# A change to a kernel

A Trainium2 kernel in raw Bass. Each change is traced through the code before it is run; then its result is given, and at the end why.

## The inputs

From the reference program:

~~~python
D_MODEL = 1024
BATCH = 1
SEQ = 1024
DEPTH = 1
N_MIXERS = 2
N_META = 16
CHUNK = 64
FRONT_PAD = CHUNK - N_META
MLSTM_HEADS = 4
MLSTM_DQK = 128
MLSTM_DV = 256
GLA_HEADS = 4
GLA_DK = 128
GLA_DV = 256
GLA_GATE_RANK = 16
GLA_TAU = 16.0
N_GROUPS = 4
EXPERTS_PER_GROUP = 8
N_EXPERTS = N_GROUPS * EXPERTS_PER_GROUP
TOP_K = 2
D_EXPERT = 512
MOE_BLOCK = 128
DEEPNORM_ALPHA = (2.0 * DEPTH) ** 0.25
DEEPNORM_BETA = (8.0 * DEPTH) ** -0.25
LN_EPS = 1e-5
NEG = -1e30
kernel_name = "hybrid_mlstm_gla_hier_moe_deepnorm"
~~~

The reference program's inputs, by name, type and shape:

~~~text
x: float32 [1, 1024, 1024]
meta_tokens: float32 [16, 1024]
l0_w_in: float32 [1024, 3080]
l0_b_gates: float32 [8]
l0_head_norm_w: float32 [1024]
l0_w_out: float32 [1024, 1024]
l0_ln1_g: float32 [1024]
l0_ln1_b: float32 [1024]
l0_w_group: float32 [1024, 4]
l0_b_group: float32 [4]
l0_w_router: float32 [1024, 32]
l0_b_router: float32 [32]
l0_w_gate: float32 [32, 1024, 512]
l0_w_up: float32 [32, 1024, 512]
l0_w_down: float32 [32, 512, 1024]
l0_ln2_g: float32 [1024]
l0_ln2_b: float32 [1024]
l1_w_in: float32 [1024, 3088]
l1_w_gate_up: float32 [16, 512]
l1_b_gate: float32 [512]
l1_head_norm_w: float32 [1024]
l1_w_out: float32 [1024, 1024]
l1_ln1_g: float32 [1024]
l1_ln1_b: float32 [1024]
l1_w_group: float32 [1024, 4]
l1_b_group: float32 [4]
l1_w_router: float32 [1024, 32]
l1_b_router: float32 [32]
l1_w_gate: float32 [32, 1024, 512]
l1_w_up: float32 [32, 1024, 512]
l1_w_down: float32 [32, 512, 1024]
l1_ln2_g: float32 [1024]
l1_ln2_b: float32 [1024]
~~~

## The kernel

This version passes the check below. Parts that the changes do not touch are left out, as marked.

~~~python
import concourse.bass as bass
from concourse import mybir
F32 = mybir.dt.float32
F32R = mybir.dt.float32r
BF16 = mybir.dt.bfloat16
I32 = mybir.dt.int32
U32 = mybir.dt.uint32
ALU = mybir.AluOpType
ACT = mybir.ActivationFunctionType
AX = mybir.AxisListType.X
P = 128
D = 1024
KC = D // P
NMETA = 16
T = 1040
L = 116
NT = 9
TP = L * NT
H = 4
DQ = 128
DV = 256
QSCALE = DQ ** -0.5
ALPHA = 2.0 ** 0.25
EPS = 1e-5
NEG = -1e30
GROUPS = 4
PER_GROUP = 8
NE = 32
FE = 512
FC = FE // P
PIECE = 4096
EXTRA = 16
ITEMS = NE + EXTRA
OUT_ROWS = T - NMETA
NF = OUT_ROWS // P
def wait(eng, sem, value):
    if isinstance(value, int) and value <= 0:
        return
    eng.wait_ge(sem, value)
def rows_of(eng, c):
    if isinstance(c, int):
        return slice(c * L, c * L + L)
    return bass.ds(eng.snap(c * L), L)
def build(nc, hcat, w_in, b_gates, head_norm_w, w_out, ln1_g, ln1_b, w_group, b_group, w_router,
          b_router, w_gate, w_up, w_down, ln2_g, ln2_b, out):
    dma_ok = nc.allow_non_contiguous_dma(reason="small parameter vectors and gate columns")
    dma_ok.__enter__()
    proj = nc.dram_tensor("proj", (TP, 3072), F32).ap()
    h1_dram = nc.dram_tensor("h1_rows", (TP, D), F32).ap()
    ys = nc.dram_tensor("expert_rows", (2 * T, D), F32).ap()
    wts_dram = nc.dram_tensor("pair_weights", (TP, 2), F32).ap()
    base = (nc.sbuf_base + 63) // 64 * 64
    cursor = [base]
    def at(name, shape, dt=F32):
        n = 1
        for s in shape[1:]:
            n *= s
        t = nc.alloc_sbuf_tensor_at(name, list(shape), dt, offset=cursor[0])
        cursor[0] += (n * (2 if dt == BF16 else 4) + 31) // 32 * 32
        assert cursor[0] <= nc.sbuf_usable_end, (name, cursor[0])
        return t
    stream_base = cursor[0]
    raw = [at(f"raw{s}", [P, PIECE]) for s in range(3)]
# ... lines 64 to 66 left out
    ident = at("ident", [P, P])
# ... lines 68 to 95 left out
    lg = at("lg", [P, NT, GROUPS + NE])
# ... lines 97 to 120 left out
    ew = at("ew", [P, H * L])
    sw = at("sw", [P, H * L])
    num = at("num", [P, H, DV + 1])
    cst = at("cst", [P, H, DV + 1])
    gt = at("gt", [P, H, DV])
    gated = at("gated", [P, H, DV])
    ohi = at("ohi", [P, KC, L], F32R)
    olo = at("olo", [P, KC, L], F32R)
    z1 = at("z1", [P, D])
    h1t = at("h1t", [P, D])
    h1T = at("h1T", [P, KC, L])
    g1 = at("g1", [P, D])
    b1 = at("b1", [P, D])
    wgr = at("wgr", [P, KC, GROUPS + NE])
    bgr = at("bgr", [P, GROUPS + NE])
    bst = at("bst", [P, H, 6])
    bmv = at("bmv", [P, H, 2])
    ep = at("ep", [P, 8, H])
    lst = at("lst", [P, 2, 6])
    lmv = at("lmv", [P, 4])
    cursor[0] = region
    route_base = cursor[0]
# ... lines 143 to 151 left out
    yt = [at(f"yt{i}", [P, D]) for i in range(2)]
    tix = [at(f"tix{i}", [P, 1], I32) for i in range(2)]
    dix = [at(f"dix{i}", [P, 1], I32) for i in range(2)]
    cursor[0] = route_base
    KN = 2 * NT
# ... lines 157 to 190 left out
    fmv = at("fmv", [P, 4])
    assert cursor[0] <= stream_end
    ps = [nc.alloc_psum_tensor(f"bank{i}", [P, 512], F32) for i in range(8)]
    S = {}
    def sem(name):
        if name not in S:
            S[name] = nc.alloc_semaphore(name)
        return S[name]
# ... lines 199 to 213 left out
    N = {n: sem(n) for n in names}
    def piece_src(g):
        w, c = (w_in, (4, 0, 1, 2, 3, 5)[g]) if g < 6 else (w_out, g - 6)
        return w[:, c * 512:(c + 1) * 512].rearrange("(p k) n -> p k n", k=KC)
    def landed_count(g):
        return 16 * (g // 3 + (g % 3 > 0))
# ... lines 220 to 223 left out
    def rows_load(eng, dst, src, s):
        eng.dma_start(dst[0:112], src[0:112]).then_inc(s, 16)
        eng.dma_start(dst[112:L], src[112:L]).then_inc(s, 16)
# ... lines 227 to 229 left out
    def _(sp):
        def load_piece(g):
            wait(sp, N["lo_done"], 2 * (g - 2))
            sp.dma_start(raw[g % 3][:].rearrange("p (k n) -> p k n", k=KC), piece_src(g)).then_inc(raw_landed[g % 3], 16)
        def load_expert(j, e, k):
            g_slot = (G0 + k) % 3
            wait(sp, N["lo_done"], j * 6 + 2 * (G0 + k - 2))
            src = (gate_w, up_w, down_w)[k]
            sp.dma_start(raw[g_slot][:], src[e, :, :] if isinstance(e, int) else src[bass.ds(e, 1), :, :].rearrange("e p n -> p (e n)")).then_inc(raw_landed[g_slot], 16)
        def load_x(n):
            wait(sp, N["xT_mm"], 2 * (n - 1))
            sp.dma_start(xt[n % 2][0:112, :], hcat[n * L:n * L + 112, :]).then_inc(xt_landed[n % 2], 16)
            sp.dma_start(xt[n % 2][112:L, :], hcat[n * L + 112:(n + 1) * L, :]).then_inc(xt_landed[n % 2], 16)
# ... lines 243 to 260 left out
        sp.wait_ge(N["gate_exp"], 1)
        sp.dma_start(g1[:], vec(ln1_g, P)).then_inc(N["params"], 16)
        sp.dma_start(b1[:], vec(ln1_b, P)).then_inc(N["params"], 16)
        sp.dma_start(wgr[:, :, 0:GROUPS], w_group.rearrange("(p k) n -> p k n", k=KC)).then_inc(N["params"], 16)
        sp.dma_start(wgr[:, :, GROUPS:], w_router.rearrange("(p k) n -> p k n", k=KC)).then_inc(N["params"], 16)
        sp.dma_start(bgr[:, 0:GROUPS], vec(b_group, P)).then_inc(N["params"], 16)
        sp.dma_start(bgr[:, GROUPS:], vec(b_router, P)).then_inc(N["params"], 16)
        def load_residual(c):
            rows = rows_of(sp, c)
            wait(sp, N["z_done"], c * 2)
            rows_load(sp, hres[0:L, :], hcat[rows, :], N["h_in"])
# ... lines 272 to 313 left out
    def _(pool):
# ... lines 315 to 333 left out
        def store(u, s, col):
            wait(pool, N["bank_free"], u + 4)
            n = s[1]
            pool.dma_start(proj[n * L:(n + 1) * L, col], stage[s[0]][0:L, :]).then_inc(N["stored"], 16)
            wait(pool, N["stored"], u * 16 + 16)
            pool.sem_inc(N["stage_free"], 1)
        for n in range(NT):
            store(n, (n % 3, n), slice(4 * 512, 5 * 512))
        with pool.Fori(0, 2) as i:
            for pos in range(2 * NT):
                store(i * 18 + (NT + pos), (pos % 3, pos % NT), bass.ds(pool.snap(i * 1024 + 512 * (pos // NT)), 512))
# ... lines 345 to 347 left out
        g.memset(vext[:, :, DV:DV + 1], 1.0).then_inc(N["ones_ready"], 1)
        def front(c):
            wait(pool, N["qk_in"], c * 32 + 32)
            wait(pool, N["t_mm"], c * 3)
            wait(pool, N["u_mm"], c * 4)
            cc = bass.ds(c, 1) if not isinstance(c, int) else slice(c, c + 1)
            wint = gexp[0:L, 0, cc, :].rearrange("p n h -> p (n h)").unsqueeze(2).to_broadcast([L, H, DQ])
            wsc = gexp[0:L, 2, cc, :].rearrange("p n h -> p (n h)").unsqueeze(2).to_broadcast([L, H, DQ])
            g.tensor_tensor(qs[0:L], qk[0:L, 0], wint, ALU.mult).then_inc(N["qs_done"], 1)
            g.tensor_tensor(ks[0:L], qk[0:L, 1], wsc, ALU.mult).then_inc(N["qs_done"], 1)
        def back(c):
            rows = rows_of(pool, c)
            wait(pool, N["ln_done"], c + 1)
            wait(pool, N["h1_stored"], c * 16)
            wait(pool, N["ht_mm"], c * 2)
            g.tensor_tensor(h1t[0:L, :], z1[0:L, :], g1[0:L, :], ALU.mult)
            pool.drain()
            g.tensor_tensor(h1t[0:L, :], h1t[0:L, :], b1[0:L, :], ALU.add).then_inc(N["h1_done"], 1)
            wait(pool, N["h1_done"], c + 1)
            pool.dma_start(h1_dram[rows, :], h1t[0:L, :]).then_inc(N["h1_stored"], 16)
        pool.wait_ge(N["params"], 16 * 9)
        front(0)
        front(1)
        front(2)
        back(0)
        with pool.Fori(2, NT - 1) as i:
            front(i + 1)
            back(i - 1)
        back(NT - 2)
        back(NT - 1)
        pool.wait_ge(N["lg_done"], NT)
        pool.wait_ge(N["h1_stored"], 16 * NT)
        g.iota(r_iota[:].bitcast(I32), [[1, P]], base=0, channel_multiplier=0)
        g.iota(r_thr[:].bitcast(I32), [[P, 8]], base=P, channel_multiplier=0)
        g.iota(r_kn[0:L, 0, :].rearrange("p (k n) -> p k n", k=2).bitcast(I32), [[1, 2], [2 * L, NT]], base=1, channel_multiplier=2)
        pool.drain()
        g.tensor_copy(r_iota[:], r_iota[:].bitcast(I32))
        g.tensor_copy(r_thr[:], r_thr[:].bitcast(I32))
        g.tensor_copy(r_kn[0:L, 1, :], r_kn[0:L, 0, :].bitcast(I32))
        g.memset(r_kn[0:L, 2, :], 1.0)
        pool.drain()
# ... lines 389 to 398 left out
        def gather(j, b):
            jj = slice(j, j + 1) if isinstance(j, int) else bass.ds(j, 1)
            wait(pool, gathered[b], (j - b) * 8)
            g.tensor_copy(tix[b][:], tokrow[:, jj])
            pool.drain()
            wait(pool, N["xgT_mm"], (j - 1) * 2 if not isinstance(j, int) or j > 1 else 0)
            pool.sem_inc(N["pool_passed"], 1)
            g.indirect_dma_start(xg[b][:], None, h1_dram[0:T, :], bass.IndirectOffsetOnAxis(tix[b][:].bitcast(U32), 0),
                                 bounds_check=last_token, oob_is_err=False).then_inc(gathered[b], 16)
        def scatter(j, b):
            jj = slice(j, j + 1) if isinstance(j, int) else bass.ds(j, 1)
            wait(pool, scattered[b], (j - b) * 8)
            g.tensor_copy(dix[b][:], dstrow[:, jj])
            pool.drain()
            wait(pool, N["y_cp"], j * 2 + 2)
            pool.sem_inc(N["pool_passed"], 1)
            g.indirect_dma_start(ys[0:2 * T, :], bass.IndirectOffsetOnAxis(dix[b][:].bitcast(U32), 0), yt[b][:], None,
                                 bounds_check=last_row, oob_is_err=False).then_inc(scattered[b], 16)
# ... lines 417 to 443 left out
    def _(act):
# ... lines 445 to 462 left out
        def x_hi(n):
            for q in (2 * n, 2 * n + 1):
                half = q % 2
                act.wait_ge(N["xT_mm"], q + 1)
                a.activation(xhi[:, 4 * half:4 * half + 4, n * L:(n + 1) * L], ps[4 + q % 4][:, 0:4 * L].rearrange("p (k t) -> p k t", k=4), ACT.Copy).then_inc(N["x_hi"], 1)
        def evac(u, s, func):
            wait(act, N["blk_mm"], u + 1)
            wait(act, N["stage_free"], u + 1)
            a.activation(stage[s][0:L, :], ps[s][0:L, :], func).then_inc(N["bank_free"], 1)
# ... lines 472 to 474 left out
        act.wait_ge(N["params"], 48)
        a.activation(wg_hi[:], wg_raw[:], ACT.Copy).then_inc(N["gate_l"], 1)
        for n in range(NT):
            if n + 2 < NT:
# ... lines 479 to 482 left out
        act.wait_ge(N["gate_l"], 2)
        a.activation(gtmp[0:L], glf[0:L], ACT.Exp, scale=-1.0).then_inc(N["gate_l"], 1)
        act.wait_ge(N["gate_l"], 4)
        a.activation(gtmp[0:L], gtmp[0:L], ACT.Ln).then_inc(N["gate_l"], 1)
# ... lines 487 to 497 left out
        hi(7)
        def front(c):
            L3 = lambda t: t[:, 0:H * L]
            wait(act, N["t_mm"], c * 3 + 1)
            wait(act, N["s_mm"], c)
            a.activation(L3(qT), ps[4][:, 0:H * L], ACT.Copy, scale=QSCALE).then_inc(N["t_cp"], 1)
            wait(act, N["t_mm"], c * 3 + 2)
            a.activation(L3(kT), ps[5][:, 0:H * L], ACT.Copy).then_inc(N["t_cp"], 1)
            wait(act, N["t_mm"], c * 3 + 3)
            wait(act, N["n_mm"], c * 4)
            a.activation(L3(qsT), ps[6][:, 0:H * L], ACT.Copy).then_inc(N["t_cp"], 1)
            wait(act, N["e_mm"], c + 1)
            wait(act, N["sw_done"], c)
            for h in range(H):
                bias = ga[0:L, c, h:h + 1] if isinstance(c, int) else ga[0:L, bass.ds(c, 1), h:h + 1].rearrange("p n h -> p (n h)")
                last = a.activation(ew[0:L, h * L:(h + 1) * L], ps[7][0:L, h * L:(h + 1) * L], ACT.Exp, bias=bias)
            last.then_inc(N["ew_done"], 1)
        def copy_num(c):
            wait(act, N["gt_done"], c)
            for h in range(H):
                wait(act, N["n_mm"], c * 4 + (h + 1))
                a.activation(num[0:L, h, :], ps[5 + h % 2][0:L, 0:DV + 1], ACT.Copy).then_inc(N["num_done"], 1)
        def tail(c):
            for q in range(2):
                wait(act, N["ht_mm"], c * 2 + (q + 1))
                wait(act, N["lg_mm"], c)
                a.activation(h1T[:, 4 * q:4 * q + 4, :], ps[2 + q][:, 0:4 * L].rearrange("p (k t) -> p k t", k=4), ACT.Copy).then_inc(N["ht_cp"], 1)
        def back_split(c):
            for q in range(2):
                wait(act, N["ot_mm"], c * 2 + (q + 1))
                wait(act, N["y_mm"], c * 2)
                a.activation(ohi[:, 4 * q:4 * q + 4, :], ps[q][:, 0:4 * L].rearrange("p (k t) -> p k t", k=4), ACT.Copy).then_inc(N["o_hi"], 1)
        def scale(c):
            wait(act, N["gt_done"], c + 1)
            wait(act, N["ot_mm"], c * 2)
            for h in range(H):
                last = a.activation(gated[0:L, h, :], gt[0:L, h, :], ACT.Copy, scale=ep[0:L, 5, h:h + 1])
            last.then_inc(N["gated_done"], 1)
        front(0)
        copy_num(0)
        scale(0)
        front(1)
        back_split(0)
        copy_num(1)
        scale(1)
        with act.Fori(2, NT) as i:
            front(i)
            back_split(i - 1)
            tail(i - 2)
            copy_num(i)
            scale(i)
        back_split(NT - 1)
        tail(NT - 2)
        tail(NT - 1)
        def hi_expert(j, k):
            slot = (G0 + k) % 3
            wait(act, raw_landed[slot], j * 16 + landed_count(G0 + k))
            used, per = ((N["g_mm"], 1), (N["u2_mm"], 1), (N["y2_mm"], 2))[k]
            wait(act, used, j * per)
            for part in range(2):
                c = slice(part * 2048, (part + 1) * 2048)
                a.activation(whi[k][:, c], raw[slot][:, c], ACT.Copy).then_inc(N["hi_done"], 1)
        def xg_hi(j, b):
            for q in range(2):
                wait(act, N["xgT_mm"], j * 2 + (q + 1))
                if q == 0:
                    wait(act, N["u2_mm"], j - 1)
                a.activation(xghi[b][:, 4 * q:4 * q + 4, :].rearrange("p k t -> p (k t)"), ps[q][:], ACT.Copy).then_inc(N["xg_hi"], 1)
        def mid(j):
            wait(act, N["g_mm"], j + 1)
            wait(act, N["gu_done"], j)
            a.activation(sg[:], ps[2][:], ACT.Silu).then_inc(N["silu_done"], 1)
            wait(act, N["guT_mm"], j + 1)
            wait(act, N["y2_mm"], j * 2)
            a.activation(ghi[:].rearrange("p k t -> p (k t)"), ps[4][:], ACT.Copy).then_inc(N["g_hi"], 1)
        def y_out(j, b):
            wait(act, scattered[b], (j - b) * 8)
            for q in range(2):
                wait(act, N["y2_mm"], j * 2 + (q + 1))
                a.activation(yt[b][:, q * 512:(q + 1) * 512], ps[5 + q][:], ACT.Copy).then_inc(N["y_cp"], 1)
        act.wait_ge(N["y_mm"], 2 * NT)
        hi_expert(0, 0)
# ... lines 580 to 587 left out
        def item(j, b, last=False):
            if not last:
                hi_expert(j + 1, 0)
                xg_hi(j + 1, 1 - b)
            mid(j)
            if not last:
                hi_expert(j + 1, 1)
            y_out(j, b)
            if not last:
                hi_expert(j + 1, 2)
# ... lines 598 to 604 left out
        for n in range(NF):
            b = n % 2
            act.wait_ge(y_landed[b], 32 * (n // 2 + 1))
            wait(act, N["f_out_done"], n - 1)
            a.activation(zz[b][:], hh[b][:], ACT.Copy, scale=ALPHA).then_inc(N["y0_done"], 1)
    @block.vector
    def _(dve):
        v = nc.vector
        tt, ts, stt = v.tensor_tensor, v.tensor_scalar, v.scalar_tensor_tensor
        def rsqrt(y, x, tmp):
            ts(x, x, EPS, None, ALU.add)
            dve.drain()
            ts(y.bitcast(I32), x.bitcast(I32), 1, None, ALU.logical_shift_right)
            dve.drain()
            ts(y.bitcast(I32), y.bitcast(I32), -1.0, float(0x5F3759DF), ALU.mult, ALU.add)
            dve.drain()
            for _ in range(3):
                tt(tmp, y, y, ALU.mult)
                dve.drain()
                stt(tmp, tmp, -0.5, x, ALU.mult, ALU.mult)
                dve.drain()
                stt(y, tmp, 1.5, y, ALU.add, ALU.mult)
                dve.drain()
        def lo(g):
            for part in range(2):
                wait(dve, N["hi_done"], 2 * g + part + 1)
                if g < 6:
                    c = slice(part * 2048, (part + 1) * 2048)
                    last = tt(wlo[g % 2][:, c], raw[g % 3][:, c], whi[g % 2][:, c].bitcast(F32), ALU.subtract)
                else:
                    for k in range(4 * part, 4 * part + 4):
                        c = slice(k * 512, (k + 1) * 512)
                        last = stt(wlo[g % 2][:, c], raw[g % 3][:, c], hnw[:, k:k + 1], whi[g % 2][:, c].bitcast(F32), ALU.mult, ALU.subtract)
                last.then_inc(N["lo_done"], 1)
        def x_lo(n):
            for q in (2 * n, 2 * n + 1):
                half = q % 2
                dve.wait_ge(N["x_hi"], q + 1)
                cols = (slice(None), slice(4 * half, 4 * half + 4), slice(n * L, (n + 1) * L))
                tt(xlo[cols], ps[4 + q % 4][:, 0:4 * L].rearrange("p (k t) -> p k t", k=4), xhi[cols].bitcast(F32), ALU.subtract).then_inc(N["x_lo"], 1)
        x_lo(0)
        lo(0)
        x_lo(1)
        dve.wait_ge(N["gate_l"], 1)
        tt(wg_lo[:], wg_raw[:], wg_hi[:].bitcast(F32), ALU.subtract).then_inc(N["gate_mm"], 1)
        for n in range(2, NT):
            x_lo(n)
# ... lines 652 to 655 left out
        dve.drain()
        stt(glf[0:L], gts[0:L, :, H:2 * H], -1.0, gts[0:L, :, H:2 * H], ALU.mult, ALU.max).then_inc(N["gate_l"], 1)
        dve.wait_ge(N["gate_l"], 3)
        ts(gtmp[0:L], gtmp[0:L], 1.0, None, ALU.add).then_inc(N["gate_l"], 1)
        dve.wait_ge(N["gate_l"], 5)
        stt(glf[0:L], gts[0:L, :, H:2 * H], 0.0, gtmp[0:L], ALU.min, ALU.subtract).then_inc(N["a_rows"], 1)
        for g in range(2, 6):
            lo(g)
        dve.wait_ge(N["b_mm"], 1)
        v.tensor_copy(gb[0:L].rearrange("p n h -> p (n h)"), ps[6][0:L, 0:NT * H])
        dve.drain()
        tt(ga[0:L], gts[0:L, :, 0:H], gb[0:L], ALU.subtract).then_inc(N["a_rows"], 1)
        dve.wait_ge(N["aT_mm"], 1)
        v.tensor_copy(at_[:, 0:4, :].rearrange("p n t -> p (n t)"), ps[6][0:H, 0:4 * L])
# ... lines 670 to 688 left out
        mlast = gmc[:, :, NT:2 * NT].rearrange("p h n -> p n h")
        tt(garg[0:L, 0], mprev[0:L], gcm[0:L], ALU.subtract)
        stt(garg[0:L, 1], gb[0:L], -1.0, gcm[0:L], ALU.mult, ALU.subtract)
        tt(garg[0:L, 2], ga[0:L], mlast[0:L], ALU.subtract)
        tt(warg[:], mprev, mlast, ALU.subtract).then_inc(N["m_rows"], 1)
        dve.wait_ge(N["m_rows"], 3)
        ts(gexp[0:L, 0], gexp[0:L, 0], QSCALE, None, ALU.mult).then_inc(N["gate_exp"], 1)
        lo(7)
        v.memset(cst[:], 0.0).then_inc(N["c_done"], 1)
        def front(c):
            wait(dve, N["s_mm"], c + 1)
            wait(dve, N["ew_done"], c + 1)
            wait(dve, N["n_mm"], c * 4)
            tt(sw[0:L, :], ps[4][0:L, 0:H * L], ew[0:L, :], ALU.mult).then_inc(N["sw_done"], 1)
        def state(c):
            cc = slice(c, c + 1) if isinstance(c, int) else bass.ds(c, 1)
            dve.drain()
            for h in range(H):
                wait(dve, N["u_mm"], c * 4 + (h + 1))
                stt(cst[:, h, :], cst[:, h, :], wprev[:, cc, h:h + 1].rearrange("p n h -> p (n h)"), ps[(7, 0)[h % 2]][:, 0:DV + 1], ALU.mult, ALU.add).then_inc(N["c_done"], 1)
        def tail(c):
            wait(dve, N["lg_mm"], c + 1)
            cc = slice(c, c + 1) if isinstance(c, int) else bass.ds(c, 1)
            tt(lg[0:L, cc, :].rearrange("p n g -> p (n g)"), ps[5][0:L, 0:GROUPS + NE], bgr[0:L, :], ALU.add).then_inc(N["lg_done"], 1)
        def back_split(c):
            for q in range(2):
                wait(dve, N["o_hi"], c * 2 + (q + 1))
                s = slice(4 * q, 4 * q + 4)
                tt(olo[:, s, :], ps[q][:, 0:4 * L].rearrange("p (k t) -> p k t", k=4), ohi[:, s, :].bitcast(F32), ALU.subtract).then_inc(N["o_lo"], 1)
        def head_norm(c):
            cc = slice(c, c + 1) if isinstance(c, int) else bass.ds(c, 1)
            wait(dve, N["num_done"], c * 4 + 4)
            for h in range(H):
                v.bn_stats(bst[0:L, h, :], num[0:L, h, 0:DV])
            den = num[0:L, :, DV:DV + 1].rearrange("p h o -> p (h o)")
            stt(ep[0:L, 0, :], den, -1.0, den, ALU.mult, ALU.max)
            dve.drain()
            for h in range(H):
                v.bn_aggr(bmv[0:L, h, :], bst[0:L, h, :])
            tt(ep[0:L, 1, :], ep[0:L, 0, :], gexp[0:L, 1, cc, :].rearrange("p n h -> p (n h)"), ALU.max)
            dve.drain()
            v.reciprocal(ep[0:L, 2, :], ep[0:L, 1, :])
            dve.drain()
            tt(ep[0:L, 3, :], ep[0:L, 2, :], ep[0:L, 2, :], ALU.mult)
            dve.drain()
            tt(ep[0:L, 4, :], ep[0:L, 3, :], bmv[0:L, :, 1:2].rearrange("p h o -> p (h o)"), ALU.mult)
            dve.drain()
            rsqrt(ep[0:L, 6, :], ep[0:L, 4, :], ep[0:L, 7, :])
            wait(dve, N["gated_done"], c)
            tt(ep[0:L, 5, :], ep[0:L, 6, :], ep[0:L, 2, :], ALU.mult)
            wait(dve, N["o_in"], c * 32 + 32)
            for h in range(H):
                last = stt(gt[0:L, h, :], num[0:L, h, 0:DV], bmv[0:L, h, 0:1], osig[0:L, h, :], ALU.subtract, ALU.mult)
            last.then_inc(N["gt_done"], 1)
        def residual(c, q):
            s = slice(q * 512, (q + 1) * 512)
            if q == 0:
                wait(dve, N["h_in"], c * 32 + 32)
                wait(dve, N["h1_done"], c)
            wait(dve, N["y_mm"], c * 2 + (q + 1))
            stt(z1[0:L, s], hres[0:L, s], ALPHA, ps[2 + q][0:L, :], ALU.mult, ALU.add).then_inc(N["z_done"], 1)
        def norm(c):
            dve.drain()
            for q in range(2):
                v.bn_stats(lst[0:L, q, :], z1[0:L, q * 512:(q + 1) * 512])
            dve.drain()
            v.bn_aggr(lmv[0:L, 0:2], lst[0:L, :, :].rearrange("p a b -> p (a b)"))
            dve.drain()
            rsqrt(lmv[0:L, 2:3], lmv[0:L, 1:2], lmv[0:L, 3:4])
            ts(z1[0:L, :], z1[0:L, :], lmv[0:L, 0:1], lmv[0:L, 2:3], ALU.subtract, ALU.mult).then_inc(N["ln_done"], 1)
        front(0)
        state(0)
        head_norm(0)
        dve.wait_ge(N["params"], 16 * 9)
        front(1)
        back_split(0)
        residual(0, 0)
        state(1)
        head_norm(1)
        residual(0, 1)
        norm(0)
        with dve.Fori(2, NT) as i:
            front(i)
            back_split(i - 1)
            tail(i - 2)
            residual(i - 1, 0)
            state(i)
            head_norm(i)
            residual(i - 1, 1)
            norm(i - 1)
        back_split(NT - 1)
        tail(NT - 2)
        residual(NT - 1, 0)
        residual(NT - 1, 1)
        norm(NT - 1)
        tail(NT - 1)
        def lo_expert(j, k):
            slot = (G0 + k) % 3
            for part in range(2):
                c = slice(part * 2048, (part + 1) * 2048)
                wait(dve, N["hi_done"], j * 6 + (2 * (G0 + k) + part + 1))
                tt(wlo[k][:, c], raw[slot][:, c], whi[k][:, c].bitcast(F32), ALU.subtract).then_inc(N["lo_done"], 1)
        lo_expert(0, 0)
        lo_expert(0, 1)
        dve.wait_ge(N["r_arg"], 1)
        dve.wait_ge(N["lg_done"], NT)
        def over_last(ap, k):
            return ap.unsqueeze(2).to_broadcast([ap.shape[0], ap.shape[1], k])
        def over_mid(ap, k):
            return ap.unsqueeze(1).to_broadcast([ap.shape[0], k, ap.shape[1]])
        def red(out, in_, op):
            v.tensor_reduce(out, in_, AX, op)
        i4 = over_mid(r_iota[0:L, 0:GROUPS], NT)
        i8 = over_mid(r_iota[0:L, 0:PER_GROUP], NT)
        gl = lg[0:L, :, 0:GROUPS]
        sc = lambda k: r_s[0:L, k, :]
        red(sc(0), gl, ALU.max)
        dve.drain()
        tt(r_eq4[0:L], gl, over_last(sc(0), GROUPS), ALU.is_lt)
        tt(r_g4[0:L], gl, over_last(sc(0), GROUPS), ALU.subtract)
        dve.drain()
        stt(r_eq4[0:L], r_eq4[0:L], 64.0, i4, ALU.mult, ALU.add)
# ... lines 811 to 822 left out
        for k in range(2):
# ... lines 824 to 833 left out
            if k == 0:
                stt(r_in[0:L], r_oh8[0:L, 0], -3e38, r_in[0:L], ALU.mult, ALU.add)
                dve.drain()
        tt(sc(5), sc(3), sc(2), ALU.subtract).then_inc(N["r_arg"], 1)
        oh5 = r_oh[0:L].rearrange("p (k n) (g e) -> p k n g e", k=2, g=GROUPS)
        for k in range(2):
# ... lines 840 to 916 left out
        dve.drain()
        ts(tokrow[:], dstrow[:], 1, None, ALU.arith_shift_right).then_inc(N["routed"], 1)
        def xg_lo(j, b):
            for q in range(2):
                wait(dve, N["xg_hi"], j * 2 + (q + 1))
                s = slice(4 * q, 4 * q + 4)
                tt(xglo[b][:, s, :].rearrange("p k t -> p (k t)"), ps[q][:], xghi[b][:, s, :].rearrange("p k t -> p (k t)").bitcast(F32), ALU.subtract).then_inc(N["xg_lo"], 1)
        def times_up(j):
            wait(dve, N["silu_done"], j + 1)
            wait(dve, N["u2_mm"], j + 1)
            tt(gu[:], sg[:], ps[3][:], ALU.mult).then_inc(N["gu_done"], 1)
        def hidden_lo(j):
            wait(dve, N["g_hi"], j + 1)
            tt(glo[:].rearrange("p k t -> p (k t)"), ps[4][:], ghi[:].rearrange("p k t -> p (k t)").bitcast(F32), ALU.subtract).then_inc(N["g_lo"], 1)
        lo_expert(0, 2)
        xg_lo(0, 0)
        pairs_m1 = dve.value_load(npm1[0:1, 0:1], min_val=NE // 2 - 1, max_val=ITEMS // 2 - 1)
        def item(j, b, last=False):
            if not last:
                lo_expert(j + 1, 0)
            times_up(j)
            if not last:
                xg_lo(j + 1, 1 - b)
            hidden_lo(j)
            if not last:
                lo_expert(j + 1, 1)
                lo_expert(j + 1, 2)
        item(0, 0)
        item(1, 1)
        with dve.Fori(1, pairs_m1) as i:
            item(i * 2, 0)
            item(i * 2 + 1, 1)
# ... lines 949 to 951 left out
        for n in range(NF):
            b = n % 2
            dve.wait_ge(N["y0_done"], n + 1)
            stt(zz[b][:], yy[b][:, 0, :], wts2[:, n, 0:1], zz[b][:], ALU.mult, ALU.add)
            dve.drain()
            stt(zz[b][:], yy[b][:, 1, :], wts2[:, n, 1:2], zz[b][:], ALU.mult, ALU.add).then_inc(N["fsum_done"], 1)
            dve.drain()
            for q in range(2):
                v.bn_stats(fst[:, q, :], zz[b][:, q * 512:(q + 1) * 512])
            dve.drain()
            v.bn_aggr(fmv[:, 0:2], fst[:].rearrange("p a b -> p (a b)"))
            dve.drain()
            rsqrt(fmv[:, 2:3], fmv[:, 1:2], fmv[:, 3:4])
            ts(zz[b][:], zz[b][:], fmv[:, 0:1], fmv[:, 2:3], ALU.subtract, ALU.mult).then_inc(N["fnorm_done"], 1)
    @block.tensor
    def _(pe):
        t = nc.tensor
        def mm3(out, lh, ll, rh, rl, first, last):
            t.matmul(out, lh, rh, start=first, stop=False)
            t.matmul(out, lh, rl, start=False, stop=False)
            return t.matmul(out, ll, rh, start=False, stop=last)
        pe.wait_ge(N["consts"], 1)
        def x_T(n):
            pe.wait_ge(xt_landed[n % 2], 32 * (n // 2 + 1))
            xv = xt[n % 2][:].rearrange("p (m k) -> p k m", k=KC)
            for half in range(2):
                q = 2 * n + half
                wait(pe, N["x_lo"], q - 3)
                for k in range(4):
                    last = t.transpose(ps[4 + q % 4][:, k * L:(k + 1) * L], xv[0:L, 4 * half + k, :], ident[0:L, 0:L])
                last.then_inc(N["xT_mm"], 1)
        def project(u, n, s, slot):
            wh = whi[slot][:].rearrange("p (k n) -> p k n", k=KC)
            wl = wlo[slot][:].rearrange("p (k n) -> p k n", k=KC)
            wait(pe, N["bank_free"], u + 1)
            c = slice(n * L, (n + 1) * L)
            for k in range(KC):
                last = mm3(ps[s][0:L, :], xhi[:, k, c], xlo[:, k, c], wh[:, k, :], wl[:, k, :], k == 0, k == KC - 1)
            last.then_inc(N["blk_mm"], 1)
        def gates(n):
            c = slice(n * L, (n + 1) * L)
            for k in range(KC):
                last = mm3(ps[3][0:L, n * 8:(n + 1) * 8], xhi[:, k, c], xlo[:, k, c], wg_hi[:, k, :], wg_lo[:, k, :], k == 0, k == KC - 1)
            if n == NT - 1:
                last.then_inc(N["gate_mm"], 1)
# ... lines 997 to 1013 left out
        def sums_of_log_f():
            pe.wait_ge(N["a_rows"], 1)
            t.matmul(ps[6][0:L, 0:NT * H], upto[0:L, :], glf[0:L].rearrange("p n h -> p (n h)"), start=True, stop=True).then_inc(N["b_mm"], 1)
        def a_by_head_0():
            pe.wait_ge(N["a_rows"], 2)
            for n in range(8):
                last = t.transpose(ps[6 + n // 4][0:H, (n % 4) * L:(n % 4 + 1) * L], ga[0:L, n, :], ident[0:L, 0:L])
            last.then_inc(N["aT_mm"], 1)
        def a_by_head_1():
            pe.wait_ge(N["aT_mm"], 2)
            t.transpose(ps[6][0:H, 0:L], ga[0:L, 8, :], ident[0:L, 0:L])
            for n in range(NT):
                last = t.matmul(ps[6][0:H, 480 + n:481 + n], glf[0:L, n, :], ones[0:L, 0:1], start=True, stop=True)
            last.then_inc(N["aT_mm"], 1)
        def maxima():
            pe.wait_ge(N["m_rows"], 1)
            for n in range(NT):
                t.transpose(ps[6][0:L, n * H:(n + 1) * H], cm[:, n, :], ident[0:H, 0:H])
            for h in range(H):
                last = t.matmul(ps[7][:, h * 2 * NT:(h + 1) * 2 * NT], selpos[:, h, :], mcl[:], start=True, stop=True)
            last.then_inc(N["mb_mm"], 1)
# ... lines 1035 to 1040 left out
        def transposes(c):
            wait(pe, N["qk_in"], c * 32 + 32)
            wait(pe, N["sw_done"], c)
            wait(pe, N["num_done"], c * 4)
            for h in range(H):
                last = t.transpose(ps[4][:, h * L:(h + 1) * L], qk[0:L, 0, h, :], ident[0:L, 0:L])
            last.then_inc(N["t_mm"], 1)
            for h in range(H):
                last = t.transpose(ps[5][:, h * L:(h + 1) * L], qk[0:L, 1, h, :], ident[0:L, 0:L])
            last.then_inc(N["t_mm"], 1)
            wait(pe, N["qs_done"], c * 2 + 2)
            for h in range(H):
                last = t.transpose(ps[6][:, h * L:(h + 1) * L], qs[0:L, h, :], ident[0:L, 0:L])
            last.then_inc(N["t_mm"], 1)
        def scores(c):
            wait(pe, N["c_done"], c * 4 + 1)
            for h in range(H):
                rhs = cm[:, c, :] if isinstance(c, int) else cm[:, bass.ds(c, 1), :].rearrange("p n t -> p (n t)")
                out_h = ps[7][0:L, h * L:(h + 1) * L]
                t.matmul(out_h, identb[0:L, :], maskb[0:L, :], start=True, stop=False)
                last = t.matmul(out_h, selneg[:, h, 0:L], rhs, start=False, stop=True)
            last.then_inc(N["e_mm"], 1)
            wait(pe, N["t_cp"], c * 3 + 2)
            for h in range(H):
                last = t.matmul(ps[4][0:L, h * L:(h + 1) * L], kT[:, h * L:(h + 1) * L], qT[:, h * L:(h + 1) * L], start=True, stop=True)
            last.then_inc(N["s_mm"], 1)
        def attend(c):
            wait(pe, N["sw_done"], c + 1)
            wait(pe, N["t_cp"], c * 3 + 3)
            wait(pe, N["v_in"], c * 32 + 32)
            wait(pe, N["lg_done"], c - 1)
            wait(pe, N["o_lo"], c * 2)
            if isinstance(c, int) and c == 0:
                pe.wait_ge(N["ones_ready"], 1)
            for h in range(H):
                wait(pe, N["num_done"], c * 4 + (h - 1))
                t.matmul(ps[5 + h % 2][0:L, 0:DV + 1], sw[0:L, h * L:(h + 1) * L], vext[0:L, h, :], start=True, stop=False)
                t.matmul(ps[5 + h % 2][0:L, 0:DV + 1], qsT[:, h * L:(h + 1) * L], cst[:, h, :], start=False, stop=True).then_inc(N["n_mm"], 1)
                wait(pe, N["c_done"], c * 4 + h)
                t.matmul(ps[(7, 0)[h % 2]][:, 0:DV + 1], ks[0:L, h, :], vext[0:L, h, :], start=True, stop=True).then_inc(N["u_mm"], 1)
        def gated_T(c):
            wait(pe, N["gated_done"], c + 1)
            wait(pe, N["c_done"], c * 4 + 5)
            gv = gated[:].rearrange("p h d -> p (h d)").rearrange("p (m k) -> p k m", k=KC)
            for q in range(2):
                for k in range(4):
                    last = t.transpose(ps[q][:, k * L:(k + 1) * L], gv[0:L, 4 * q + k, :], ident[0:L, 0:L])
                last.then_inc(N["ot_mm"], 1)
        def tail(c, i):
            wait(pe, N["h1_done"], c + 1)
            hv = h1t[:].rearrange("p (m k) -> p k m", k=KC)
            for q in range(2):
                for k in range(4):
                    last = t.transpose(ps[2 + q][:, k * L:(k + 1) * L], hv[0:L, 4 * q + k, :], ident[0:L, 0:L])
                last.then_inc(N["ht_mm"], 1)
            wait(pe, N["ht_cp"], c * 2 + 2)
            wait(pe, N["t_cp"], i * 3 + 3)
            if isinstance(i, int):
                wait(pe, N["num_done"], 4 * NT)
            for k in range(KC):
                last = t.matmul(ps[5][0:L, 0:GROUPS + NE], h1T[:, k, :], wgr[:, k, :], start=k == 0, stop=k == KC - 1)
            last.then_inc(N["lg_mm"], 1)
        def out_half(c, q):
            wait(pe, N["o_lo"], c * 2 + 2)
            wait(pe, N["z_done"], c * 2 + q - 1)
            wh = whi[q][:].rearrange("p (k n) -> p k n", k=KC)
            wl = wlo[q][:].rearrange("p (k n) -> p k n", k=KC)
            for k in range(KC):
                last = mm3(ps[2 + q][0:L, :], ohi[:, k, :], olo[:, k, :], wh[:, k, :], wl[:, k, :], k == 0, k == KC - 1)
            last.then_inc(N["y_mm"], 1)
        pe.wait_ge(N["bank_free"], 3 + 6 * NT)
        pe.wait_ge(N["gate_exp"], 1)
        transposes(0)
        scores(0)
        attend(0)
        transposes(1)
        scores(1)
        gated_T(0)
        pe.wait_ge(N["lo_done"], 2 * G0)
        out_half(0, 0)
        attend(1)
        out_half(0, 1)
        pe.wait_ge(N["params"], 16 * 9)
        with pe.Fori(2, NT) as i:
            transposes(i)
            scores(i)
            gated_T(i - 1)
            tail(i - 2, i)
            out_half(i - 1, 0)
            attend(i)
            out_half(i - 1, 1)
        gated_T(NT - 1)
        tail(NT - 2, NT - 1)
        out_half(NT - 1, 0)
        out_half(NT - 1, 1)
        tail(NT - 1, NT - 1)
        pe.wait_ge(N["r_hot"], 1)
        t.matmul(ps[2][0:L, 0:NT * NE], beforeb[0:L, :], r_a[0:L, 0:NT, :].rearrange("p n e -> p (n e)"), start=True, stop=False)
        t.matmul(ps[2][0:L, 0:NT * NE], onesb[0:L, 0:L], r_acum[0:L, 0:NT, :].rearrange("p n e -> p (n e)"), start=False, stop=True)
        t.matmul(ps[3][:, 0:NE], onesb[0:L, :], r_acum[0:L, NT, :], start=True, stop=True).then_inc(N["rk_mm"], 1)
        pe.wait_ge(N["r_rhs_done"], 1)
        for q in range(2 * NT):
            last = t.matmul(ps[2][:, 0:ITEMS], r_ohr[0:L, q, :], r_rhs[0:L, q, :], start=q == 0, stop=q == 2 * NT - 1)
        last.then_inc(N["v_mm"], 1)
        def rows_T(j, b):
            wait(pe, gathered[b], (j - b) * 8 + 16)
            wait(pe, N["xg_lo"], j * 2)
            xv = xg[b][:].rearrange("p (m k) -> p k m", k=KC)
            for q in range(2):
                for k in range(4):
                    last = t.transpose(ps[q][:, k * P:(k + 1) * P], xv[:, 4 * q + k, :], ident[:])
                last.then_inc(N["xgT_mm"], 1)
        def item(j, b, last_item=False):
            def up_or_gate(k, bank):
                wait(pe, N["lo_done"], j * 6 + 2 * (G0 + k + 1))
                wh = whi[k][:].rearrange("p (k n) -> p k n", k=KC)
                wl = wlo[k][:].rearrange("p (k n) -> p k n", k=KC)
                for kk in range(KC):
                    last = mm3(ps[bank][:], xghi[b][:, kk, :], xglo[b][:, kk, :], wh[:, kk, :], wl[:, kk, :], kk == 0, kk == KC - 1)
                return last
            wait(pe, N["xg_lo"], j * 2 + 2)
            wait(pe, N["silu_done"], j)
# ... lines 1163 to 1195 left out
_INS = ["w_in", "b_gates", "head_norm_w", "w_out", "ln1_g", "ln1_b", "w_group", "b_group", "w_router",
        "b_router", "w_gate", "w_up", "w_down", "ln2_g", "ln2_b"]
def kernel(x, meta_tokens, **params):
# ... lines 1199 to 1205 left out
    args = [nc.dram_tensor("hcat", rows.shape, F32, kind="ExternalInput").ap()]
    for name in _INS:
        arrays["l0_" + name] = np.ascontiguousarray(params["l0_" + name])
        args.append(nc.dram_tensor("l0_" + name, arrays["l0_" + name].shape, F32, kind="ExternalInput").ap())
    out = nc.dram_tensor("out", (OUT_ROWS, D), F32, kind="ExternalOutput").ap()
# ... lines 1211 to 1214 left out
~~~

## The check

Each version is built for the chip and then run in the instruction-level simulator with its race detector on. The run must end, and the outputs must be finite and agree with the reference within bounds. A version can fail by a data race, a semaphore race, a deadlock, NaN or inf, wrong values, a read of memory that it has not written, or a refusal by the build. The simulator fills memory that was never written with NaN and refuses most reads of bytes that still belong to an earlier tile.

## Change 1, to the kernel above

~~~diff
--- before.py
+++ after.py
@@ -37,6 +37,8 @@
     if isinstance(value, int) and value <= 0:
         return
     eng.wait_ge(sem, value)
+def is_tile(c):
+    return not isinstance(c, int) or 0 <= c < NT
 def rows_of(eng, c):
     if isinstance(c, int):
         return slice(c * L, c * L + L)
@@ -127,6 +129,7 @@
     ohi = at("ohi", [P, KC, L], F32R)
     olo = at("olo", [P, KC, L], F32R)
     z1 = at("z1", [P, D])
+    z1n = at("z1n", [P, D])
     h1t = at("h1t", [P, D])
     h1T = at("h1T", [P, KC, L])
     g1 = at("g1", [P, D])
@@ -360,21 +363,24 @@
             wait(pool, N["ln_done"], c + 1)
             wait(pool, N["h1_stored"], c * 16)
             wait(pool, N["ht_mm"], c * 2)
-            g.tensor_tensor(h1t[0:L, :], z1[0:L, :], g1[0:L, :], ALU.mult)
+            g.tensor_tensor(h1t[0:L, :], z1n[0:L, :], g1[0:L, :], ALU.mult)
             pool.drain()
             g.tensor_tensor(h1t[0:L, :], h1t[0:L, :], b1[0:L, :], ALU.add).then_inc(N["h1_done"], 1)
             wait(pool, N["h1_done"], c + 1)
             pool.dma_start(h1_dram[rows, :], h1t[0:L, :]).then_inc(N["h1_stored"], 16)
         pool.wait_ge(N["params"], 16 * 9)
+        def body(i):
+            if is_tile(i - 2):
+                back(i - 2)
+            if is_tile(i + 1):
+                front(i + 1)
         front(0)
-        front(1)
-        front(2)
-        back(0)
-        with pool.Fori(2, NT - 1) as i:
-            front(i + 1)
-            back(i - 1)
-        back(NT - 2)
-        back(NT - 1)
+        for i in range(3):
+            body(i)
+        with pool.Fori(3, NT - 1) as i:
+            body(i)
+        for i in range(NT - 1, NT + 2):
+            body(i)
         pool.wait_ge(N["lg_done"], NT)
         pool.wait_ge(N["h1_stored"], 16 * NT)
         g.iota(r_iota[:].bitcast(I32), [[1, P]], base=0, channel_multiplier=0)
@@ -517,11 +523,11 @@
             for h in range(H):
                 wait(act, N["n_mm"], c * 4 + (h + 1))
                 a.activation(num[0:L, h, :], ps[5 + h % 2][0:L, 0:DV + 1], ACT.Copy).then_inc(N["num_done"], 1)
-        def tail(c):
+        def h1_T(c):
             for q in range(2):
                 wait(act, N["ht_mm"], c * 2 + (q + 1))
                 wait(act, N["lg_mm"], c)
-                a.activation(h1T[:, 4 * q:4 * q + 4, :], ps[2 + q][:, 0:4 * L].rearrange("p (k t) -> p k t", k=4), ACT.Copy).then_inc(N["ht_cp"], 1)
+                a.activation(h1T[:, 4 * q:4 * q + 4, :], ps[5 + q][:, 0:4 * L].rearrange("p (k t) -> p k t", k=4), ACT.Copy).then_inc(N["ht_cp"], 1)
         def back_split(c):
             for q in range(2):
                 wait(act, N["ot_mm"], c * 2 + (q + 1))
@@ -533,22 +539,22 @@
             for h in range(H):
                 last = a.activation(gated[0:L, h, :], gt[0:L, h, :], ACT.Copy, scale=ep[0:L, 5, h:h + 1])
             last.then_inc(N["gated_done"], 1)
-        front(0)
-        copy_num(0)
-        scale(0)
-        front(1)
-        back_split(0)
-        copy_num(1)
-        scale(1)
-        with act.Fori(2, NT) as i:
-            front(i)
-            back_split(i - 1)
-            tail(i - 2)
-            copy_num(i)
-            scale(i)
-        back_split(NT - 1)
-        tail(NT - 2)
-        tail(NT - 1)
+        def body(i):
+            if is_tile(i):
+                front(i)
+            if is_tile(i - 1):
+                scale(i - 1)
+                back_split(i - 1)
+            if is_tile(i - 3):
+                h1_T(i - 3)
+            if is_tile(i):
+                copy_num(i)
+        for i in range(3):
+            body(i)
+        with act.Fori(3, NT) as i:
+            body(i)
+        for i in range(NT, NT + 3):
+            body(i)
         def hi_expert(j, k):
             slot = (G0 + k) % 3
             wait(act, raw_landed[slot], j * 16 + landed_count(G0 + k))
@@ -625,6 +631,19 @@
                 dve.drain()
                 stt(y, tmp, 1.5, y, ALU.add, ALU.mult)
                 dve.drain()
+        def rsqrt_column(y, x, tmp):
+            ts(x, x, EPS, None, ALU.add)
+            dve.drain()
+            ts(y.bitcast(I32), x.bitcast(I32), 1, None, ALU.logical_shift_right)
+            ts(x, x, -0.5, None, ALU.mult)
+            dve.drain()
+            ts(y.bitcast(I32), y.bitcast(I32), -1.0, float(0x5F3759DF), ALU.mult, ALU.add)
+            dve.drain()
+            for _ in range(3):
+                stt(tmp, y, y, x, ALU.mult, ALU.mult)
+                dve.drain()
+                stt(y, tmp, 1.5, y, ALU.add, ALU.mult)
+                dve.drain()
         def lo(g):
             for part in range(2):
                 wait(dve, N["hi_done"], 2 * g + part + 1)
@@ -706,10 +725,10 @@
             for h in range(H):
                 wait(dve, N["u_mm"], c * 4 + (h + 1))
                 stt(cst[:, h, :], cst[:, h, :], wprev[:, cc, h:h + 1].rearrange("p n h -> p (n h)"), ps[(7, 0)[h % 2]][:, 0:DV + 1], ALU.mult, ALU.add).then_inc(N["c_done"], 1)
-        def tail(c):
+        def logits(c):
             wait(dve, N["lg_mm"], c + 1)
             cc = slice(c, c + 1) if isinstance(c, int) else bass.ds(c, 1)
-            tt(lg[0:L, cc, :].rearrange("p n g -> p (n g)"), ps[5][0:L, 0:GROUPS + NE], bgr[0:L, :], ALU.add).then_inc(N["lg_done"], 1)
+            tt(lg[0:L, cc, :].rearrange("p n g -> p (n g)"), ps[1][0:L, 0:GROUPS + NE], bgr[0:L, :], ALU.add).then_inc(N["lg_done"], 1)
         def back_split(c):
             for q in range(2):
                 wait(dve, N["o_hi"], c * 2 + (q + 1))
@@ -743,45 +762,46 @@
         def residual(c, q):
             s = slice(q * 512, (q + 1) * 512)
             if q == 0:
+                wait(dve, N["ln_done"], c)
                 wait(dve, N["h_in"], c * 32 + 32)
-                wait(dve, N["h1_done"], c)
             wait(dve, N["y_mm"], c * 2 + (q + 1))
             stt(z1[0:L, s], hres[0:L, s], ALPHA, ps[2 + q][0:L, :], ALU.mult, ALU.add).then_inc(N["z_done"], 1)
-        def norm(c):
+        def row_stats(c):
             dve.drain()
             for q in range(2):
                 v.bn_stats(lst[0:L, q, :], z1[0:L, q * 512:(q + 1) * 512])
-            dve.drain()
+        def norm(c):
             v.bn_aggr(lmv[0:L, 0:2], lst[0:L, :, :].rearrange("p a b -> p (a b)"))
             dve.drain()
-            rsqrt(lmv[0:L, 2:3], lmv[0:L, 1:2], lmv[0:L, 3:4])
-            ts(z1[0:L, :], z1[0:L, :], lmv[0:L, 0:1], lmv[0:L, 2:3], ALU.subtract, ALU.mult).then_inc(N["ln_done"], 1)
-        front(0)
-        state(0)
-        head_norm(0)
+            rsqrt_column(lmv[0:L, 2:3], lmv[0:L, 1:2], lmv[0:L, 3:4])
+            wait(dve, N["h1_done"], c)
+            ts(z1n[0:L, :], z1[0:L, :], lmv[0:L, 0:1], lmv[0:L, 2:3], ALU.subtract, ALU.mult).then_inc(N["ln_done"], 1)
+        def body(i):
+            if is_tile(i):
+                front(i)
+            if is_tile(i - 2):
+                residual(i - 2, 1)
+                row_stats(i - 2)
+            if is_tile(i - 1):
+                back_split(i - 1)
+            if is_tile(i - 2):
+                dve.drain()
+                norm(i - 2)
+            if is_tile(i - 1):
+                residual(i - 1, 0)
+            if is_tile(i - 3):
+                logits(i - 3)
+            if is_tile(i):
+                state(i)
+                head_norm(i)
+        body(0)
         dve.wait_ge(N["params"], 16 * 9)
-        front(1)
-        back_split(0)
-        residual(0, 0)
-        state(1)
-        head_norm(1)
-        residual(0, 1)
-        norm(0)
-        with dve.Fori(2, NT) as i:
-            front(i)
-            back_split(i - 1)
-            tail(i - 2)
-            residual(i - 1, 0)
-            state(i)
-            head_norm(i)
-            residual(i - 1, 1)
-            norm(i - 1)
-        back_split(NT - 1)
-        tail(NT - 2)
-        residual(NT - 1, 0)
-        residual(NT - 1, 1)
-        norm(NT - 1)
-        tail(NT - 1)
+        for i in range(1, 3):
+            body(i)
+        with dve.Fori(3, NT) as i:
+            body(i)
+        for i in range(NT, NT + 3):
+            body(i)
         def lo_expert(j, k):
             slot = (G0 + k) % 3
             for part in range(2):
@@ -961,7 +981,7 @@
             dve.drain()
             v.bn_aggr(fmv[:, 0:2], fst[:].rearrange("p a b -> p (a b)"))
             dve.drain()
-            rsqrt(fmv[:, 2:3], fmv[:, 1:2], fmv[:, 3:4])
+            rsqrt_column(fmv[:, 2:3], fmv[:, 1:2], fmv[:, 3:4])
             ts(zz[b][:], zz[b][:], fmv[:, 0:1], fmv[:, 2:3], ALU.subtract, ALU.mult).then_inc(N["fnorm_done"], 1)
     @block.tensor
     def _(pe):
@@ -1068,7 +1088,6 @@
             wait(pe, N["sw_done"], c + 1)
             wait(pe, N["t_cp"], c * 3 + 3)
             wait(pe, N["v_in"], c * 32 + 32)
-            wait(pe, N["lg_done"], c - 1)
             wait(pe, N["o_lo"], c * 2)
             if isinstance(c, int) and c == 0:
                 pe.wait_ge(N["ones_ready"], 1)
@@ -1081,24 +1100,29 @@
         def gated_T(c):
             wait(pe, N["gated_done"], c + 1)
             wait(pe, N["c_done"], c * 4 + 5)
+            wait(pe, N["lg_done"], c - 2)
             gv = gated[:].rearrange("p h d -> p (h d)").rearrange("p (m k) -> p k m", k=KC)
             for q in range(2):
                 for k in range(4):
                     last = t.transpose(ps[q][:, k * L:(k + 1) * L], gv[0:L, 4 * q + k, :], ident[0:L, 0:L])
                 last.then_inc(N["ot_mm"], 1)
-        def tail(c, i):
+        def h1_T(c, i):
+            if is_tile(i):
+                wait(pe, N["t_cp"], i * 3 + 3)
+            else:
+                wait(pe, N["num_done"], 4 * NT)
+                wait(pe, N["ht_cp"], c * 2)
             wait(pe, N["h1_done"], c + 1)
             hv = h1t[:].rearrange("p (m k) -> p k m", k=KC)
             for q in range(2):
                 for k in range(4):
-                    last = t.transpose(ps[2 + q][:, k * L:(k + 1) * L], hv[0:L, 4 * q + k, :], ident[0:L, 0:L])
+                    last = t.transpose(ps[5 + q][:, k * L:(k + 1) * L], hv[0:L, 4 * q + k, :], ident[0:L, 0:L])
                 last.then_inc(N["ht_mm"], 1)
+        def logits(c):
             wait(pe, N["ht_cp"], c * 2 + 2)
-            wait(pe, N["t_cp"], i * 3 + 3)
-            if isinstance(i, int):
-                wait(pe, N["num_done"], 4 * NT)
+            wait(pe, N["lg_done"], c)
             for k in range(KC):
-                last = t.matmul(ps[5][0:L, 0:GROUPS + NE], h1T[:, k, :], wgr[:, k, :], start=k == 0, stop=k == KC - 1)
+                last = t.matmul(ps[1][0:L, 0:GROUPS + NE], h1T[:, k, :], wgr[:, k, :], start=k == 0, stop=k == KC - 1)
             last.then_inc(N["lg_mm"], 1)
         def out_half(c, q):
             wait(pe, N["o_lo"], c * 2 + 2)
@@ -1110,30 +1134,30 @@
             last.then_inc(N["y_mm"], 1)
         pe.wait_ge(N["bank_free"], 3 + 6 * NT)
         pe.wait_ge(N["gate_exp"], 1)
-        transposes(0)
-        scores(0)
-        attend(0)
-        transposes(1)
-        scores(1)
-        gated_T(0)
+        def body(i):
+            if is_tile(i):
+                transposes(i)
+                scores(i)
+            if is_tile(i - 3):
+                h1_T(i - 3, i)
+            if is_tile(i - 1):
+                gated_T(i - 1)
+                out_half(i - 1, 0)
+            if is_tile(i - 3):
+                logits(i - 3)
+            if is_tile(i):
+                attend(i)
+            if is_tile(i - 1):
+                out_half(i - 1, 1)
+        body(0)
         pe.wait_ge(N["lo_done"], 2 * G0)
-        out_half(0, 0)
-        attend(1)
-        out_half(0, 1)
+        for i in range(1, 3):
+            body(i)
         pe.wait_ge(N["params"], 16 * 9)
-        with pe.Fori(2, NT) as i:
-            transposes(i)
-            scores(i)
-            gated_T(i - 1)
-            tail(i - 2, i)
-            out_half(i - 1, 0)
-            attend(i)
-            out_half(i - 1, 1)
-        gated_T(NT - 1)
-        tail(NT - 2, NT - 1)
-        out_half(NT - 1, 0)
-        out_half(NT - 1, 1)
-        tail(NT - 1, NT - 1)
+        with pe.Fori(3, NT) as i:
+            body(i)
+        for i in range(NT, NT + 3):
+            body(i)
         pe.wait_ge(N["r_hot"], 1)
         t.matmul(ps[2][0:L, 0:NT * NE], beforeb[0:L, :], r_a[0:L, 0:NT, :].rearrange("p n e -> p (n e)"), start=True, stop=False)
         t.matmul(ps[2][0:L, 0:NT * NE], onesb[0:L, 0:L], r_acum[0:L, 0:NT, :].rearrange("p n e -> p (n e)"), start=False, stop=True)
~~~

### Trace

1. The hunks, in diff order.
- `is_tile`: true for a non-int index, or for an int in 0..8.
- `z1n`: a new [P, D] F32 buffer, 4096 bytes per partition, inside the overlay.
- Pool: `back` reads `z1n`; `body(i)` runs `back(i-2)` then `front(i+1)`.
- ACT: `tail` becomes `h1_T`, reading banks 5 and 6 instead of 2 and 3; `scale` moves into the next trip.
- DVE: `rsqrt_column`; logits read from bank 1; `residual`, `row_stats`, `norm` split across trips, `norm` writing `z1n`.
- The final norm uses `rsqrt_column` on `fmv`.
- PE: `attend` loses its `lg_done` wait, `gated_T` gains one; `h1_T` uses banks 5/6, `logits` bank 1; new loop order.

2. Loop coverage. Pool runs body 0..2, Fori 3..7, then 8..10. `front(0)` stands alone; bodies 0..7 give `front(1..8)`, bodies 2..10 give `back(0..8)`. Each runs once. ACT, DVE and PE run 0..2, 3..8 and 9..11, so offsets 1, 2 and 3 each cover tiles 0..8 once. Inside the Fori the smallest index is 3-3=0, and `wait(pe, N["lg_done"], c - 2)` with c=i-1 is 0 at i=3, so no dynamic wait is negative.

3. `z1n` and `z1`. Does DVE overwrite `z1n` while Pool reads it? `wait(dve, N["h1_done"], c)` requires `back(c-1)`, whose read of `z1n` precedes its drain and the increment. Pool reads after `ln_done >= c+1`, so the bytes are written first. `residual(c,0)` rewrites the first half of `z1` after `ln_done >= c`, the completion of `norm(c-1)`. The second half is written a body later, also after that norm. `row_stats` drains before reading `z1`.

4. `lst` and `lmv`. `row_stats(i-2)` writes `lst`; at i=2 `back_split(1)` follows, then `dve.drain()`, then `bn_aggr`. The drain removed from `row_stats`' end is thus restored in `body`. In body(10), with no back_split, it is still there.

5. `rsqrt_column`. With X=x+EPS, y gets the shift of X's bits, then x becomes -0.5X. The pair `ts(y..., x...)` and `ts(x, x, -0.5...)` has no drain between: is that a hazard? It is write-after-read on x; the reader is ahead in a strict FIFO, and the first add is drained. The Trainium skill page on VectorE warns of same-engine read-after-write; no such read exists here, since the second instruction reads x from before the preceding drain. Then tmp=y·y·(-0.5X) and y=(tmp+1.5)·y, the Newton step. The scalar operand `y` is [L,1] or [P,1] F32, a legal pointer scalar, and every use is a column. All operands start at partition 0. `lmv[0:1]`, the mean, is not changed. Values hold.

6. Banks 5 and 6. At i=3: `transposes(3)` waits `num_done >= 12`, so tile 2's numerators are out. `h1_T(0,3)` waits `t_cp >= 12`, so ACT has copied kT and qsT of tile 3. ACT then copies both halves, and `logits(0)` waits `ht_cp >= 2` before `attend(3)` reuses the banks. At the end, i=9 waits `num_done >= 36` and `ht_cp >= 12`; i=10 waits `ht_cp >= 14`, tile 6 copied; i=11 waits 16. No bank is written under a reader.

7. Bank 1. Does `logits(i-3)` overwrite the gated transpose of i-1? `out_half(i-1,0)` comes earlier on PE and waits `o_lo >= 2i`, both halves of `back_split(i-1)` on DVE, which itself follows ACT's read. Conversely `gated_T(i)` in the next body waits `lg_done >= i-2`, the count reached when `logits(i-3)` is read. At i=10 and 11 there is no `gated_T`; there `wait(pe, N["lg_done"], c)` covers successive logits (7, then 8). The wait dropped from `attend` guarded bank 5, where logits no longer live.

8. Banks 0, 2, 3, 4 and 7. Bank 0: `attend(i)` waits `o_lo >= 2i` before writing u, and `gated_T` waits `c_done >= 4(i-1)+5`, counting the memset. Banks 2/3 now hold only `out_half`: half 0 of tile c waits `z_done >= 2c-1`, half 1 waits 2c. DVE order is residual(0,0), (0,1), (1,0), (1,1), so those counts name the previous readers exactly. Bank 4 is rewritten after `sw_done`, bank 7 by u after `sw_done >= c+1`.

9. SBUF buffers on ACT's new order. `scale(i-1)` now runs after `front(i)`; does DVE overwrite `ep` row 5 or `gt` first? `head_norm(i)` waits `gated_done >= i` before both. `copy_num(i)` waits `gt_done >= i`, freeing `num`. `gated` is freed by `ot_mm >= 2(i-1)`. `h1T` is rewritten after `lg_mm >= c`; `h1t` after `ht_mm >= 2c` and `h1_stored >= 16c`. `ohi` is rewritten after `y_mm >= 2c`; that also implies `olo` was consumed.

10. Deadlock, trip i=5. PE `transposes(5)` needs Pool `front(5)`, in Pool body 4 after `back(2)`. `back(2)` needs `norm(2)`, in DVE body 4, and `ht_mm >= 4`, from `h1_T(1)` in PE body 4. `norm(2)` needs `residual(2,1)`, whose `y_mm >= 6` comes from PE body 3, and `h1_done >= 2` from Pool body 3. `front(5)` needs `u_mm >= 20`, `attend(4)`. All lie in earlier trips of PE.
 Then `h1_T(2,5)` needs `h1_done >= 3`, that same `back(2)`. `gated_T(4)` needs ACT `scale(4)`, after ACT `front(5)`, whose inputs PE has already issued. `out_half(4,0)` needs `back_split(4)`; DVE reaches it after `front(5)` and `residual(3,1)`, with `y_mm >= 8` from PE body 4. ACT `h1_T(2)` follows its back_split, `logits(2)` follows that, and `attend(5)` precedes DVE `state(5)` and ACT `copy_num(5)`. No cycle among these four engines.

11. SP. `wait(sp, N["z_done"], c * 2)` in `load_residual(c)` now clears only in DVE body c+1, after `front(c+1)`, which needs q/k of tile c+1. If SP queued `load_residual(c)` ahead of that load, the engines would lock. The order of SP's calls is in left-out lines; the printed lines show no such order, so this stays open. If the residual load follows the next tile's q/k, the chain closes.

12. Prologue, end and space. PE waits `params` before trip 3, the first `logits`; DVE's first `logits` is also trip 3, after its own wait. `lo_done >= 2*G0` is waited before `out_half(0,0)`. Pool's route work waits `lg_done` 9 and `h1_stored` 144, so `z1n` and its neighbours are dead by then. The 4096-byte growth cannot be totalled, since the offsets are left out.

13. Weighing. The riskiest new access is `logits` into bank 1 beside the gated transposes; `o_lo` in `out_half` and the new `lg_done` wait in `gated_T` close it in both directions. The residual risks are the unseen SP order (deadlock) and the space total. No printed line yields a fault, so the forecast is a pass.

Verdict before the run: it passes the check (chance of passing: 77 in 100).

### Result

The version passed the check.

## Why change 1 passed

A near version failed with a data race:

~~~text
RaceCondition: Single-core race (core 0)
WRITE(z1_117) without proper synchronization with prior op READ(z1_117) which is DVE instruction #177, but this WRITE is only synchronized with DVE instructions through #176.
Prior Instruction I-2230 : DVE TensorScalarPtr out=[dt.float32@z1n_118_set:[[1024, 116], [1, 1024]]] in=[dt.float32@z1_117_set:[[1024, 116], [1, 1024]], dt.float32@lmv_129_set:[[4, 116], [1, 1]], dt.float32@lmv_129_set+2:[[4, 116], [1, 1]]] op0=AluOpType.subtract reverse0=False op1=AluOpType.mult reverse1=False apply_transpose=False is_tensor_scalar_addr=False is_scalar_tensor_tensor=False is_tensor_tensor_scan=False negate_second_output=False  update:S[ln_done]++1
[cut]
~~~

From that version to this one:

~~~diff
--- before.py
+++ after.py
@@ -763,4 +763,5 @@
             s = slice(q * 512, (q + 1) * 512)
             if q == 0:
+                wait(dve, N["ln_done"], c)
                 wait(dve, N["h_in"], c * 32 + 32)
             wait(dve, N["y_mm"], c * 2 + (q + 1))
~~~

The easiest place to break is the in-place reuse of `z1` on the Vector queue. In `body`, `norm(i - 2)` is followed directly by `residual(i - 1, 0)`: with c = i - 1, the last instruction of `norm(c - 1)` reads all 1024 columns of `z1`, and the next compute instruction overwrites columns 0 to 511. Only waits stand between them, no drain. `wait(dve, N["ln_done"], c)` closes this, because that read carries the `ln_done` increment and c increments mean `norm(c - 1)` has completed.

The near version lacks only that line. Its message names I-2230 as the prior read: out `z1n`, in `z1` and two `lmv` columns, `update:S[ln_done]++1`, which is `norm`'s final `ts`. The write is cut off; it is likely `residual`'s `stt` for q = 0. "only synchronized with DVE instructions through #176", while the read is #177, gives the rule, from the message: queue order alone did not order this write after that read.

Before the change, `wait(dve, N["h1_done"], c)` stood in `residual` and protected `z1`, since Pool raises `h1_done` only after waiting for `ln_done`. The change moves that wait into `norm`, ahead of the write to `z1n`, where it covers nothing about the later write to `z1`.

On a chip. No chip run of this version is shown, and a pass in the simulator leaves that open.

The trace in hindsight. The forecast was right. Step 3 decided it: it rests the overwrite of the first half of `z1` on `ln_done >= c`, the completion of `norm(c-1)`, which the near run confirms as needed. Step 5 closes the write-after-read on x with "the reader is ahead in a strict FIFO"; the near message rejects that argument for `z1`, and why x is accepted is not shown. Step 13 ranked bank 1 riskiest, whereas the run that failed concerned `z1`. Step 11 left the SP order open on left-out lines, and step 12 left the space total open and took the routing buffers' placement from unseen lines; the result settles the deadlock and space doubts for this version.

To carry over. When a wait is moved because its buffer was split in two, check what else it ordered: here the old buffer's next write on the same Vector queue needed its own wait on the last reader's completion.
